# A change to a kernel

A Trainium2 kernel in raw Bass. Each change is traced through the code before it is run; then its result is given, and at the end why.

## The inputs

From the reference program:

~~~python
D_MODEL = 1024
BATCH = 1
SEQ = 256
DEPTH = 2
N_A_LAYERS = DEPTH // 2
N_B_LAYERS = DEPTH - N_A_LAYERS
HEAD_DIM = 64
MIX_WIDTH = D_MODEL
MAIN_WIDTH = 3 * MIX_WIDTH // 4
MEM_WIDTH = MIX_WIDTH // 4
CONV_CH = MAIN_WIDTH
CONV_K = 3
N_FOX_HEADS = MAIN_WIDTH // HEAD_DIM
FOX_WIDTH = N_FOX_HEADS * HEAD_DIM
N_MEM_HEADS = MEM_WIDTH // HEAD_DIM
N_MEM = 256
Q_BLOCK = 128
PEER_HEADS = 8
PEER_NKEYS = 128
PEER_N = PEER_NKEYS * PEER_NKEYS
PEER_DKEY = 256
PEER_HALF = PEER_DKEY // 2
PEER_TOPK = 16
PEER_CHUNK = 128
EPS = 1e-6
kernel_name = "yoco_shortconv_fox_memxattn_peer"
_drawn_inputs = setup_inputs
def setup_inputs(seed: int = 0) -> dict:
    key = jax.random.key(seed)
    ks = jax.random.split(key, 20)
    f32 = jnp.float32
    d = D_MODEL
    def nrm(k, shape, scale):
        return jax.random.normal(k, shape, f32) * scale
    def gain(k, shape):
        return 1.0 + 0.02 * jax.random.normal(k, shape, f32)
    return {
        "x": nrm(ks[0], (BATCH, SEQ, d), 1.0),
        "mem": nrm(ks[1], (BATCH, N_MEM, d), 1.0),
        "g_mix": gain(ks[2], (DEPTH, d)),
        "w_in_a": nrm(ks[3], (N_A_LAYERS, d, 3 * CONV_CH + MEM_WIDTH), d ** -0.5),
        "conv_w": nrm(ks[4], (N_A_LAYERS, CONV_K, CONV_CH), CONV_K ** -0.5),
        "w_in_b": nrm(ks[5], (N_B_LAYERS, d, FOX_WIDTH + MEM_WIDTH), d ** -0.5),
        "w_out": nrm(ks[6], (DEPTH, MIX_WIDTH, d), MIX_WIDTH ** -0.5),
        "g_mem": gain(ks[7], (DEPTH, d)),
        "w_mem_kv": nrm(ks[8], (DEPTH, d, 2 * MEM_WIDTH), d ** -0.5),
        "g_kv": gain(ks[9], (d,)),
        "w_kv": nrm(ks[10], (d, 2 * FOX_WIDTH + N_FOX_HEADS), d ** -0.5),
        "b_f": 2.0 + 0.1 * jax.random.normal(ks[11], (N_FOX_HEADS,), f32),
        "g_ffn": gain(ks[12], (DEPTH, d)),
        "peer_wq": nrm(ks[13], (DEPTH, d, PEER_HEADS * PEER_DKEY), d ** -0.5),
        "peer_keys": nrm(ks[14], (DEPTH, PEER_HEADS, 2, PEER_NKEYS, PEER_HALF), PEER_HALF ** -0.5),
        "peer_u": nrm(ks[15], (DEPTH, PEER_N, d), d ** -0.5),
        "peer_v": nrm(ks[16], (DEPTH, PEER_N, d), PEER_TOPK ** -0.5),
        "g_final": gain(ks[17], (d,)),
    }
def setup_inputs(seed=0):
    import zlib
    import numpy as np
    out = dict(_drawn_inputs(seed))
    spreads = {}
    factors = {'g_mem': 7.726, 'g_kv': 5.378, 'b_f': 4.577, 'g_final': 8.255, 'g_ffn': 3.56}
    for name, (base, spread) in spreads.items():
        noise = np.random.default_rng([zlib.crc32(name.encode()), seed]).standard_normal(out[name].shape)
        drawn = base * np.exp(spread * noise) if base else spread * noise
        out[name] = __import__('jax').numpy.asarray(drawn.astype(out[name].dtype))
    for name, factor in factors.items():
        out[name] = (out[name] * factor).astype(out[name].dtype)
    return out
~~~

## The kernel

This version passes the check below. Parts that the changes do not touch are left out, as marked.

~~~python
from contextlib import ExitStack
import concourse.bass as bass
from concourse import mybir
ALU = mybir.AluOpType
ACT = mybir.ActivationFunctionType
AX = mybir.AxisListType
F32 = mybir.dt.float32
U32 = mybir.dt.uint32
P = 128
D = 1024
KD = D // P
T = 256
NCH = T // P
DH = 64
CONV = 768
NB = CONV // P
NF = CONV // DH
CONV_K = 3
PC = 256
NPAIR = D // P
HEADS = 8
TOPK = 16
NKEY = 128
EPS = 1e-6
SCALE = DH ** -0.5
LOW = -3.0e38
G = 8
GROUPS = HEADS * TOPK // G
PHASES = 4
NT = 4
NT_START = 6
NW = 5
WARM_UP = 15
FOLDED = [7]
SUMMED = [s for s in range(G) if s not in FOLDED]
GP, GD = len(SUMMED), len(FOLDED)
LOOPED = GROUPS * PHASES - 2
LATE_FOLDED = {LOOPED: [1, 3, 5, 7], LOOPED + 1: [1, 3, 5, 6, 7]}
def folded(q):
    return LATE_FOLDED.get(q, FOLDED) if isinstance(q, int) else FOLDED
def summed(q):
    return [s for s in range(G) if s not in folded(q)]
def folds_before(q):
    late = range(LOOPED, q) if isinstance(q, int) else ()
    return (GD * LOOPED if late else GD * q) + sum(len(folded(n)) for n in late)
def sums_before(q):
    late = range(LOOPED, q) if isinstance(q, int) else ()
    return (GP * LOOPED if late else GP * q) + sum(len(summed(n)) for n in late)
ROUTE_PARTS = 2
def attention_pairs(ph):
    return list(range(NB, NPAIR)) if ph < 2 else list(range(NPAIR))
def make_schedule():
    def attn(ph, *ks):
        return [("attn", ph, k) for k in ks]
    def out(ph, *cols):
        return [("out", ph, i) for i in cols]
    def conv(c, *parts):
        return [("in", c, int(p[1]), p[0]) for p in parts]
    def rms(*step):
        return ("rms", step)
# ... lines 61 to 72 left out
    side = {(ph, g): [] for ph in range(PHASES) for g in range(GROUPS)}
# ... lines 74 to 88 left out
    for ph in (2, 3):
# ... lines 90 to 106 left out
    def queried(steps):
        return [x for s in steps for x in ([("query", *s[1:]), s] if s[0] == "route" else [s])]
# ... lines 109 to 111 left out
        for step in [s for s in side[key] if s[0] == "route" and s != ("route", 0, 1)]:
# ... lines 113 to 121 left out
def group_before(ph, g):
    return (ph, g - 1) if g else (ph - 1, GROUPS - 1)
PE_START, START, SIDE = make_schedule()
# ... lines 125 to 148 left out
        _, ph, k = step
# ... lines 150 to 159 left out
STEPS = PE_START + [s for ph in range(PHASES) for g in range(GROUPS) for s in SIDE[ph, g]]
TILES = [t for s in STEPS for t in step_tiles(s)]
TILE = {t: n for n, t in enumerate(TILES)}
def place_tiles():
    bank, turn, last = {}, {}, [-1] * NT_START
# ... lines 165 to 177 left out
        last[b] = n
# ... lines 179 to 182 left out
BANK, TURN, USES = place_tiles()
NOW = [("route", 0, 0), ("route", 0, 1)]
ROUTES = [s[1:] for s in STEPS if s[0] == "route"]
assert ROUTES == [s[1:] for s in STEPS if s[0] == "query"]
LAST_ROUTE = {ph: [r for r in ROUTES if r[0] == ph][-1] for ph in range(PHASES)}
# ... lines 188 to 200 left out
LAST_USE = {}
for _t in TILES:
    if piece_of(_t):
        LAST_USE[piece_of(_t)] = _t
HELD = [("c", 0), ("b", 0), ("u", 1), ("c", 1), ("b", 1), ("u", 2), ("c", 2), ("b", 2)]
GUEST = ("q", 0, 1)
PIECES = [p for p in LAST_USE if p not in HELD and p != GUEST]
PIECE = {t: n for n, t in enumerate(PIECES)}
for _n in range(NW, len(PIECES)):
    assert TILE[LAST_USE[PIECES[_n - NW]]] < min(TILE[t] for t in TILES if piece_of(t) == PIECES[_n])
def trunk(nc, x, mem, g_mix, w_in_a, conv_w, w_in_b, w_out, g_mem, w_mem_kv, g_kv, w_kv, b_f, g_ffn,
          peer_wq, peer_keys, peer_u, peer_v, g_final, out):
    u_rows = peer_u.rearrange("l n d -> (l n) d")
    v_rows = peer_v.rearrange("l n d -> (l n) d")
    NEXP = peer_u.shape[1]
# ... lines 216 to 221 left out
        w, col = {
            "mk": lambda: (w_mem_kv[key[1]], 0),
            "mv": lambda: (w_mem_kv[key[1]], PC),
            "u": lambda: (w_in_a[0], PC * key[1]),
            "c": lambda: (w_in_a[0], CONV + PC * key[1]),
            "b": lambda: (w_in_a[0], 2 * CONV + PC * key[1]),
# ... lines 228 to 235 left out
    with ExitStack() as ctx:
        def sb(name, shape, dt=F32):
            return ctx.enter_context(nc.sbuf_tensor(name, shape, dt))
        def sem(name):
            return ctx.enter_context(nc.semaphore(name))
        u_ring = sb("u_ring", [P, G, D])
        v_ring = sb("v_ring", [P, G, D])
        w_ring = sb("w_ring", [P, NW, KD * PC])
        xres = sb("xres", [P, NCH, D])
# ... lines 245 to 263 left out
        diag = sb("diag", [P, 2 * G, P])
        TAIL = CONV_K - 1
# ... lines 266 to 279 left out
        dots = sb("dots", [P, 2 * G])
        gelus = sb("gelus", [P, 2 * G])
        idx_all = sb("idx_all", [P, 2 * HEADS * TOPK], U32)
        gates = sb("gates", [P, 2, HEADS * TOPK])
# ... lines 284 to 299 left out
        GM, GMEM, GKV, CW = 0, 2 * KD, 4 * KD, 5 * KD
        NROW = CW + CONV_K * NB
        acc = ctx.enter_context(nc.psum_tensor("acc", [P, D], F32))
        xf = ctx.enter_context(nc.psum_tensor("xf", [P, D], F32))
        banks = [ctx.enter_context(nc.psum_tensor(f"tile{i}", [P, 512], F32)) for i in range(NT)]
# ... lines 305 to 312 left out
        u_landed = [sem(f"u_landed{i}") for i in range(G)]
        v_landed = [sem(f"v_landed{i}") for i in range(G)]
# ... lines 315 to 321 left out
        v_added = sem("v_added")
        v_folded = sem("v_folded")
        dot_done = sem("dot_done")
        gelu_done = sem("gelu_done")
        diag_made = sem("diag_made")
        acc_read = sem("acc_read")
# ... lines 328 to 338 left out
        gate_made = [sem(f"gate_made{i}") for i in range(2)]
# ... lines 340 to 343 left out
        act_done = sem("act_done")
        y_final = sem("y_final")
        out_stored = sem("out_stored")
        def bank(key):
            return banks[BANK[key]]
        def filled(eng, key):
            eng.wait_ge(tile_filled, TILE[key] + 1)
        def emptied(eng, key):
            eng.wait_ge(tile_emptied[BANK[key]], TURN[key] + 1)
        def empties(ins, key):
            ins.then_inc(tile_emptied[BANK[key]], 1)
        def piece(key):
            if key in HELD:
                n = HELD.index(key)
                ring = (u_ring, v_ring)[n // (G // 2)]
                at = 2 * (n % (G // 2))
                return ring[:, at:at + 2, :].rearrange("p a b -> p (a b)")
            if key == GUEST:
                return kv_buf[:, 0:KD * PC]
            return w_ring[:, PIECE[key] % NW, :]
        def piece_landed(eng, key):
            if key in HELD:
                eng.wait_ge(held_landed[HELD.index(key)], 16)
            elif key == GUEST:
                eng.wait_ge(guest_landed, 16)
            else:
                eng.wait_ge(w_landed[PIECE[key] % NW], 16 * (PIECE[key] // NW + 1))
        def heads_ready(ph, h):
            return HEADS * (ph // 2) + (HEADS if ph == 1 else h + 1)
        def rms_calls():
            n = {}
            for s in STEPS + [("final", 1)]:
                if s[0] == "rms":
                    n[s[1]] = len(n)
                elif s[0] == "final":
                    n[s] = len(n)
            return n
        RMS = rms_calls()
        XN = {}
# ... lines 383 to 389 left out
        XNPOS = {s: n for n, s in enumerate(XN)}
        PAIRS = [(ph, k) for ph in range(PHASES) for k in range(len(attention_pairs(ph)))]
        PAIR = {p: n for n, p in enumerate(PAIRS)}
        block = ctx.enter_context(nc.Block())
        @block.sync
        def _(sp):
            for c in range(NCH):
                sp.dma_start(xres[:, c, :], x[0, P * c:P * c + P, :]).then_inc(x_landed[c], 16)
            for at, src in ((GM, g_mix.rearrange("l (k p) -> (l k) p", p=P)),
                            (GMEM, g_mem.rearrange("l (k p) -> (l k) p", p=P)),
                            (GKV, g_kv.rearrange("(k p) -> k p", p=P)),
                            (CW, conv_w[0].rearrange("t (k p) -> (t k) p", p=P))):
                sp.dma_start(diag[at:at + src.shape[0], 0, :], src).then_inc(rows_landed, 16)
            def load_gain_row(src):
                sp.dma_start(gain_row[:, :], src.partition_broadcast(P)).then_inc(gain_row_landed, 16)
            for key in LAST_USE:
                src = weight_source(key)
                dst = piece(key).rearrange("p (a b) -> p a b", a=src.shape[1])
                if key in HELD:
                    sp.dma_start(dst, src).then_inc(held_landed[HELD.index(key)], 16)
                    continue
                if key == GUEST:
                    filled(sp, ("mv", 0))
                    sp.dma_start(dst, src).then_inc(guest_landed, 16)
                    continue
                n = PIECE[key]
                if n >= NW:
                    filled(sp, LAST_USE[PIECES[n - NW]])
                sp.dma_start(dst, src).then_inc(w_landed[n % NW], 16)
                if key == ("out", 0, 0):
                    load_gain_row(g_ffn[0])
                if key == ("mem", 1):
                    sp.dma_start(w_f[:, :, :], w_kv.rearrange("(k p) n -> p k n", p=P)[:, :, 2 * CONV:])\
                      .then_inc(wf_landed, 16)
                    sp.dma_start(b_f_row[:, :], b_f.partition_broadcast(P)).then_inc(wf_landed, 16)
                if key == ("q", 0, 4):
                    sp.wait_ge(xffn_made, 2)
                    load_gain_row(g_ffn[1])
            sp.wait_ge(xffn_made, PHASES)
            load_gain_row(g_final)
            for c in range(NCH):
                for n, half in enumerate((slice(0, D // 2), slice(D // 2, D))):
                    sp.wait_ge(y_final, 2 * c + n + 1)
                    sp.dma_start(out[0, P * c:P * c + P, half], xn[:, half]).then_inc(out_stored, 16)
            sp.wait_ge(out_stored, 32 * NCH)
        @block.gpsimd
        def _(pool):
            pool.memset(ident[:, :], 0.0).then_inc(consts_made, 1)
            pool.memset(tri8[:, :], -1.0 / SCALE).then_inc(consts_made, 1)
            pool.memset(causal[:, :], 0.0).then_inc(consts_made, 1)
            pool.iota(iota16[:, :], pattern=[[1, TOPK]], base=0, channel_multiplier=0,
                      allow_small_or_imprecise_dtypes=True).then_inc(consts_made, 1)
            pool.wait_ge(consts_made, 4)
            pool.affine_select(out=ident[:, :], in_=ident[:, :], compare_op=ALU.not_equal, fill=1.0, base=0,
                               pattern=[[-1, P]], channel_multiplier=1).then_inc(consts_made, 1)
            pool.affine_select(out=tri8[:, 0:P], in_=tri8[:, 0:P], compare_op=ALU.is_ge, fill=0.0, base=0,
                               pattern=[[1, P]], channel_multiplier=-1).then_inc(consts_made, 1)
            pool.affine_select(out=causal[:, :], in_=causal[:, :], compare_op=ALU.is_ge, fill=LOW, base=0,
                               pattern=[[-1, P]], channel_multiplier=1).then_inc(consts_made, 1)
            def gather(rows_, ring, q, s, landed):
                ph, g = divmod(q, GROUPS)
                col = (ph % 2) * P + G * g + s
                pool.indirect_dma_start(
                    ring[:, s, :], None, rows_[:, :],
                    bass.IndirectOffsetOnAxis(idx_all[:, col:col + 1], 0),
                    element_offset=(ph // 2) * NEXP * D).then_inc(landed[s], 16)
            def gather_u(q, s):
                ph, g = divmod(q, GROUPS)
                if s == 0:
                    pool.wait_ge(idx_made[ph % 2], heads_ready(ph, g // 2))
                if q:
                    pool.wait_ge(dot_done, G * (q - 1) + s + 1)
                else:
                    filled(pool, LAST_USE[HELD[s // 2]])
                gather(u_rows, u_ring, q, s, u_landed)
            def gather_v(q, s):
                if q == 0:
                    filled(pool, LAST_USE[HELD[(G + s) // 2]])
                elif s in folded(q - 1):
                    pool.wait_ge(v_folded, folds_before(q - 1) + folded(q - 1).index(s) + 1)
                else:
                    pool.wait_ge(v_added, sums_before(q - 1) + summed(q - 1).index(s) + 1)
                gather(v_rows, v_ring, q, s, v_landed)
            last = GROUPS * PHASES - 1
            for s in range(G):
                gather_u(0, s)
            for q in range(last):
                if q == last - 1:
                    for s in range(G):
                        gather_u(last, s)
                for s in range(G):
                    gather_v(q, s)
                    if q < last - 1:
                        gather_u(q + 1, s)
            for s in range(G):
                gather_v(last, s)
        @block.scalar
        def _(act):
            def group(q, par, ph, head):
                gate = gates[:, :, :].rearrange("p a n -> p (a n)")
                act.wait_ge(dot_done, G * q + G)
                act.wait_ge(gate_made[ph % 2], heads_ready(ph, head))
                if not (isinstance(q, int) and q < 2):
                    act.wait_ge(v_folded, folds_before(q - 1))
                act.activation(gelus[:, par * G:par * G + G], dots[:, par * G:par * G + G], ACT.Gelu)\
                   .then_inc(gelu_done, 1)
                act.wait_ge(gelu_done, q + 1)
                if not (isinstance(q, int) and q < 2):
                    act.wait_ge(v_added, sums_before(q - 1))
                col = (q % 32) * G if isinstance(q, int) else (q - 32) * G
                for s in range(G):
                    act.activation(gelus[:, par * G + s:par * G + s + 1], gelus[:, par * G + s:par * G + s + 1],
                                   ACT.Copy, scale=gate[:, col + s:col + s + 1]
                                   if isinstance(q, int) else gate[:, bass.ds(col + s, 1)])\
                       .then_inc(act_done, 1)
                act.wait_ge(act_done, G * q + G)
                for s in summed(q):
                    act.activation(diag[:, par * G + s, :], ident[:, :], ACT.Copy,
                                   scale=gelus[:, par * G + s:par * G + s + 1]).then_inc(diag_made, 1)
            def root(step):
                act.wait_ge(ms_made, RMS[step] + 1)
                act.activation(stat[:, 1:2], stat[:, 0:1], ACT.Sqrt).then_inc(rms_made, 1)
            def copy_tile(key, dst, src):
                filled(act, key)
                empties(act.activation(dst, src, ACT.Copy), key)
            def side(step):
# ... lines 516 to 548 left out
                elif kind == "forget":
                    act.wait_ge(fabs_made, step[1] + 1)
                    act.activation(fz[:, 2, :], fz[:, 1, :], ACT.Exp, scale=-1.0).then_inc(fexp_made, 1)
                elif kind == "qf":
                    _, c, i = step
# ... lines 554 to 593 left out
                elif kind == "query":
                    _, ph, h = step
                    filled(act, ("q", ph, h))
                    act.activation(q_rows[:, :], bank(("q", ph, h))[:, 0:PC], ACT.Copy).then_inc(q_copied, 1)
                elif kind == "route":
                    _, ph, h = step
# ... lines 600 to 603 left out
            def gate_exp(step):
                _, ph, h = step
                n = ROUTES.index((ph, h))
                act.wait_ge(best_made, n + 1)
                act.activation(gexp[:, :], best[:, :], ACT.Exp, bias=gstat[:, 0:1],
                               accum_out=gstat[:, 1:2]).then_inc(gexp_made, 1)
            def sides(steps):
                for step in steps:
                    side(step)
                for step in steps:
                    if step[0] == "route":
                        gate_exp(step)
# ... lines 616 to 620 left out
            for ph in range(PHASES - 1):
                for g in range(GROUPS):
                    group(GROUPS * ph + g, g % 2, ph, g // 2)
                    sides(SIDE[ph, g])
            base = GROUPS * (PHASES - 1)
            for g in range(2):
                group(base + g, g, PHASES - 1, 0)
                sides(SIDE[PHASES - 1, g])
            with act.Fori(1, GROUPS // 2 - 1) as i:
                for par in range(2):
                    group(i * 2 + (base + par), par, PHASES - 1, i)
            for q in (LOOPED, LOOPED + 1):
                group(q, q % 2, PHASES - 1, GROUPS // 2 - 1)
            root(("final", 1))
        @block.tensor
        def _(pe):
            order = iter(TILES)
            def take(key):
                assert next(order) == key, key
                if TURN[key]:
                    pe.wait_ge(tile_emptied[BANK[key]], TURN[key])
                return banks[BANK[key]]
            def same_bank(key):
                assert next(order) == key, key
                return bank(key)
            def done(ins):
                ins.then_inc(tile_filled, 1)
            def project(out_ap, lhs, rhs):
                for k in range(KD):
                    ins = pe.matmul(out_ap, lhs(k), rhs(k), start=(k == 0), stop=(k == KD - 1))
                return ins
            def columns_out(key, src, width):
                t = take(key)[:, 0:2 * width].rearrange("p (a b) -> p a b", a=2)
                w = piece(piece_of(key)).rearrange("p (k n) -> p k n", k=KD)
                piece_landed(pe, piece_of(key))
                for a in range(2):
                    ins = project(t[:, a, :], lambda k: w[:, k, P * a:P * a + P], src)
                done(ins)
            def tokens_out(key, src):
                t = take(key)
                w = piece(piece_of(key)).rearrange("p (k n) -> p k n", k=KD)
                piece_landed(pe, piece_of(key))
                done(project(t[:, 0:PC], src, lambda k: w[:, k, :]))
            def transposes(key, blocks):
                t = take(key)
                for i, b in enumerate(blocks):
                    ins = pe.transpose(t[:, P * i:P * i + P], b, ident[:, :])
                done(ins)
            def group(q, par, first=False):
                for n_, s in enumerate(summed(q)):
                    pe.wait_ge(diag_made, sums_before(q) + n_ + 1)
                    pe.wait_ge(v_landed[s], 16 * q + 16)
                    for n in range(2):
                        ins = pe.matmul(acc[:, 512 * n:512 * n + 512], diag[:, par * G + s, :],
                                        v_ring[:, s, 512 * n:512 * n + 512], start=(first and s == 0), stop=False,
                                        skip_group_check=True)
                    ins.then_inc(v_added, 1)
            def side(step):
                kind = step[0]
# ... lines 680 to 836 left out
            for ph in range(PHASES - 1):
                for g in range(GROUPS):
                    for step in SIDE[ph, g]:
                        side(step)
                    if g == 0 and ph:
                        pe.wait_ge(acc_read, ph)
                    group(GROUPS * ph + g, g % 2, first=(g == 0))
            base = GROUPS * (PHASES - 1)
            for g in range(2):
                for step in SIDE[PHASES - 1, g]:
                    side(step)
                if g == 0:
                    pe.wait_ge(acc_read, PHASES - 1)
                group(base + g, g, first=(g == 0))
            with pe.Fori(1, GROUPS // 2 - 1) as i:
                for par in range(2):
                    group(i * 2 + (base + par), par)
            for q in (LOOPED, LOOPED + 1):
                group(q, q % 2)
        @block.vector
        def _(dve):
            links = [0]
            def link(ins):
                settle(mark(ins))
            def mark(ins):
                ins.then_inc(dve_done, 1)
                links[0] += 1
                return links[0]
            def settle(at):
                dve.wait_ge(dve_done, at)
            def routes_of(steps):
                for step in steps:
                    if step[0] == "route" and step not in NOW:
                        yield from route(*step[1:])
            def group(q, par, ph, between=iter(()), q_first=False):
                if not (isinstance(q, int) and q < 2):
                    dve.wait_ge(gelu_done, q - 1)
                for s in range(G):
                    dve.wait_ge(u_landed[s], 16 * q + 16)
                    dve.tensor_tensor_reduce(u_ring[:, s, :], u_ring[:, s, :], xf[:, :], 1.0, 0.0,
                                             ALU.mult, ALU.add, dots[:, par * G + s:par * G + s + 1])\
                       .then_inc(dot_done, 1)
                    if s in FOLDED and not (isinstance(q, int) and (q == 0 or q > LOOPED)):
                        fold(q - 1, 1 - par, (ph - 1 if q_first else ph) % 2, s)
                    for _ in range(ROUTE_PARTS if s else 0):
                        next(between, None)
                for _ in between:
                    pass
            def place_row(ph):
                if ph:
                    dve.wait_ge(dot_done, G * GROUPS * ph)
                else:
                    for i in range(NT, NT_START):
                        dve.wait_ge(tile_emptied[i], USES[i])
                dve.tensor_copy(xf[:, :], xffn[:, ph % 2, :]).then_inc(xf_made, 1)
                dve.wait_ge(xf_made, ph + 1)
            def fold(q, par, c, s):
                row = xres[:, c, :]
                dve.wait_ge(act_done, G * q + G)
                dve.wait_ge(v_landed[s], 16 * q + 16)
                if not (isinstance(q, int) and q == 0):
                    dve.wait_ge(v_folded, folds_before(q) + folded(q).index(s))
                dve.scalar_tensor_tensor(out=row, in0=v_ring[:, s, :], scalar=gelus[:, par * G + s:par * G + s + 1],
                                         in1=row, op0=ALU.mult, op1=ALU.add).then_inc(v_folded, 1)
            def read_sum(ph):
                q = GROUPS * (ph + 1)
                dve.wait_ge(v_added, sums_before(q))
                row = xres[:, ph % 2, :]
                if ph < PHASES - 1:
                    dve.wait_ge(v_folded, folds_before(q))
                dve.tensor_tensor(row, acc[:, :], row, ALU.add).then_inc(acc_read, 1)
                dve.wait_ge(acc_read, ph + 1)
            def fold_late():
                for q in (LOOPED, LOOPED + 1):
                    for s in folded(q):
                        if (q, s) == (LOOPED + 1, 6):
                            dve.wait_ge(v_folded, folds_before(q) + folded(q).index(s))
                            read_sum(PHASES - 1)
                        fold(q, q % 2, 1, s)
                dve.wait_ge(v_folded, folds_before(LOOPED + 2))
            def inverse_rms(step, src, scratch):
                link(dve.tensor_tensor_reduce(scratch, src, src, 1.0, 0.0, ALU.mult, ALU.add, stat[:, 3:4]))
                dve.tensor_scalar(stat[:, 0:1], stat[:, 3:4], 1.0 / D, EPS, ALU.mult, ALU.add).then_inc(ms_made, 1)
                dve.wait_ge(rms_made, RMS[step] + 1)
                link(dve.reciprocal(stat[:, 2:3], stat[:, 1:2]))
            def normalize(step, src):
                n = XNPOS[step]
                if n:
                    filled(dve, list(XN.values())[n - 1])
                inverse_rms(step, src, xn[:, :])
                dve.tensor_scalar(xn[:, :], src, stat[:, 2:3], None, ALU.mult).then_inc(xn_made, 1)
            def gained(key, dst, col):
                t = bank(key)[:, :].rearrange("p (a b) -> p a b", a=4)
                return dve.tensor_tensor(dst, t, gainT[:, col:col + 4].unsqueeze(2).to_broadcast([P, 4, P]),
                                         ALU.mult)
            def start_norm(step):
# ... lines 933 to 942 left out
                elif kind == "ffn":
# ... lines 944 to 951 left out
                    dve.scalar_tensor_tensor(out=rows_, in0=xres[:, ph % 2, :], scalar=stat[:, 2:3],
                                             in1=gain_row[:, :], op0=ALU.mult, op1=ALU.mult).then_inc(xffn_made, 1)
                    dve.wait_ge(xffn_made, ph + 1)
            def side(step):
                kind = step[0]
                if kind == "consts":
                    dve.memset(conv_in[:, :, 0:TAIL], 0.0)
                    filled(dve, ("gains",))
                    empties(dve.tensor_copy(gainT[:, 0:NROW], bank(("gains",))[:, 0:NROW]), ("gains",))
                    emptied(dve, ("gains",))
                elif kind == "rms":
                    start_norm(step[1])
                elif kind == "xnorm":
                    c = step[1]
                    for i in range(2):
                        key = ("xT", c, i)
                        filled(dve, key)
                        empties(gained(key, hT[:, 4 * i:4 * i + 4, P * c:P * c + P], GM + 4 * i), key)
                elif kind == "mem_rows":
                    _, l, c = step
                    if l:
                        filled(dve, LAST_USE[GUEST])
                    for i in range(2):
                        key = ("mT", l, c, i)
                        filled(dve, key)
                        empties(gained(key, memT[:, 4 * i:4 * i + 4, P * c:P * c + P], GMEM + KD * l + 4 * i), key)
                elif kind == "norm":
                    c = step[1]
                    filled(dve, ("qf", 0, 3) if c else ("b", 1, NB // 2 - 1))
                    for i in range(2):
                        key = ("nT", c, i)
                        filled(dve, key)
                        gained(key, hT[:, 4 * i:4 * i + 4, 0:P], GKV + 4 * i)
                        empties(gained(key, hT[:, 4 * i:4 * i + 4, P:2 * P], GM + KD + 4 * i), key)
                elif kind == "in":
                    convolve(*step[1:])
                elif kind == "forget":
                    forget(step[1])
                elif kind == "attn":
                    if step[2] < len(attention_pairs(step[1])):
                        softmax(*step[1:])
                elif kind == "out":
                    _, ph, i = step
                    filled(dve, step)
                    part = xres[:, ph % 2, PC * i:PC * i + PC]
                    empties(dve.tensor_tensor(part, part, bank(step)[:, 0:PC], ALU.add), step)
                elif kind == "ffn":
                    ph = step[1]
                    if ph >= 2:
                        filled(dve, ("q", *LAST_ROUTE[ph - 2]))
                    for i in range(2):
                        key = ("fT", ph, i)
                        filled(dve, key)
                        empties(dve.tensor_copy(fT[:, ph % 2, 4 * i:4 * i + 4, :],
                                                bank(key)[:, :].rearrange("p (a b) -> p a b", a=4)), key)
                elif kind == "route" and step in NOW:
                    for _ in route(*step[1:]):
                        pass
                elif kind == "final":
                    finish(step[1])
# ... lines 1012 to 1097 left out
            def route(ph, h):
# ... lines 1099 to 1163 left out
                if ph >= 2:
                    for s in range(G):
                        dve.wait_ge(v_landed[s], 16 * GROUPS * (ph - 1))
                col = (ph % 2) * P + TOPK * h
                dve.scalar_tensor_tensor(out=idx_all[:, col:col + TOPK], in0=picked[:, 0, :], scalar=float(NKEY),
                                         in1=picked[:, 1, :], op0=ALU.mult, op1=ALU.add).then_inc(idx_made[ph % 2], 1)
                yield
                dve.wait_ge(gexp_made, n + 1)
# ... lines 1172 to 1174 left out
                if ph >= 2:
                    dve.wait_ge(act_done, G * GROUPS * (ph - 1))
                dve.tensor_scalar(gates[:, ph % 2, TOPK * h:TOPK * h + TOPK], gexp[:, :], gstat[:, 2:3], None,
                                  ALU.mult).then_inc(gate_made[ph % 2], 1)
            def finish(c):
                if c:
                    dve.wait_ge(out_stored, 32)
                else:
                    filled(dve, ("nT", 1, 1))
                inverse_rms(("final", c), xres[:, c, :], xn[:, :])
                dve.wait_ge(gain_row_landed, 48)
                for half in (slice(0, D // 2), slice(D // 2, D)):
                    dve.scalar_tensor_tensor(out=xn[:, half], in0=xres[:, c, half], scalar=stat[:, 2:3],
                                             in1=gain_row[:, half], op0=ALU.mult, op1=ALU.mult).then_inc(y_final, 1)
            dve.wait_ge(consts_made, 7)
            for step in START:
                side(step)
            for ph in range(PHASES - 1):
                place_row(ph)
                for g in range(GROUPS):
                    group(GROUPS * ph + g, g % 2, ph, routes_of(SIDE.get(group_before(ph, g), [])), g == 0)
                    if g == 0 and ph:
                        read_sum(ph - 1)
                    for step in SIDE[ph, g]:
                        side(step)
            last = PHASES - 1
            base = GROUPS * last
            place_row(last)
            for g in range(2):
                group(base + g, g, last, routes_of(SIDE[group_before(last, g)]), g == 0)
                if g == 0:
                    read_sum(last - 1)
                for step in SIDE[last, g]:
                    side(step)
            with dve.Fori(1, GROUPS // 2 - 1) as i:
                for par in range(2):
                    group(i * 2 + (base + par), par, last)
            for q in (LOOPED, LOOPED + 1):
                group(q, q % 2, last)
            fold_late()
            finish(1)
_INS = ["x", "mem", "g_mix", "w_in_a", "conv_w", "w_in_b", "w_out", "g_mem", "w_mem_kv", "g_kv", "w_kv", "b_f",
        "g_ffn", "peer_wq", "peer_keys", "peer_u", "peer_v", "g_final"]
def kernel(**inputs):
# ... lines 1219 to 1224 left out
    for name in _INS:
        a = _np.ascontiguousarray(inputs[name])
        arrays[f"in_{name}_dram"] = a
        args.append(nc.dram_tensor(f"in_{name}_dram", a.shape, _mybir.dt.from_np(a.dtype), kind="ExternalInput").ap())
    shape = inputs["x"].shape
    args.append(nc.dram_tensor("out_dram", shape, _mybir.dt.float32, kind="ExternalOutput").ap())
# ... lines 1231 to 1234 left out
~~~

## The check

Each version is built for the chip and then run in the instruction-level simulator with its race detector on. The run must end, and the outputs must be finite and agree with the reference within bounds. A version can fail by a data race, a semaphore race, a deadlock, NaN or inf, wrong values, a read of memory that it has not written, or a refusal by the build. The simulator fills memory that was never written with NaN and refuses most reads of bytes that still belong to an earlier tile.

## Change 1, to the kernel above

~~~diff
--- before.py
+++ after.py
@@ -32,20 +32,24 @@
 NW = 5
 WARM_UP = 15
 FOLDED = [7]
-SUMMED = [s for s in range(G) if s not in FOLDED]
-GP, GD = len(SUMMED), len(FOLDED)
-LOOPED = GROUPS * PHASES - 2
-LATE_FOLDED = {LOOPED: [1, 3, 5, 7], LOOPED + 1: [1, 3, 5, 6, 7]}
+NU, NV = 6, 10
+NQ = GROUPS * PHASES
+LAST2 = NQ - 2
+BUSY = [*range(0, 4), *range(GROUPS, GROUPS + 10), *range(2 * GROUPS, 2 * GROUPS + 10)]
+BUSY_FOLDED = [2, 5, 7]
+LATE_FOLDED = {LAST2: [1, 3, 5, 7], LAST2 + 1: [1, 3, 5, 6, 7]}
 def folded(q):
-    return LATE_FOLDED.get(q, FOLDED) if isinstance(q, int) else FOLDED
+    return BUSY_FOLDED if q in BUSY else LATE_FOLDED.get(q, FOLDED)
 def summed(q):
     return [s for s in range(G) if s not in folded(q)]
 def folds_before(q):
-    late = range(LOOPED, q) if isinstance(q, int) else ()
-    return (GD * LOOPED if late else GD * q) + sum(len(folded(n)) for n in late)
+    return sum(len(folded(n)) for n in range(q))
 def sums_before(q):
-    late = range(LOOPED, q) if isinstance(q, int) else ()
-    return (GP * LOOPED if late else GP * q) + sum(len(summed(n)) for n in late)
+    return sum(len(summed(n)) for n in range(q))
+def u_place(q, s):
+    return (G * q + s) % NU, 16 * ((G * q + s) // NU + 1)
+def v_place(q, s):
+    return (G * q + s) % NV, 16 * ((G * q + s) // NV + 1)
 ROUTE_PARTS = 2
 def attention_pairs(ph):
     return list(range(NB, NPAIR)) if ph < 2 else list(range(NPAIR))
@@ -238,8 +242,8 @@
             return ctx.enter_context(nc.sbuf_tensor(name, shape, dt))
         def sem(name):
             return ctx.enter_context(nc.semaphore(name))
-        u_ring = sb("u_ring", [P, G, D])
-        v_ring = sb("v_ring", [P, G, D])
+        u_ring = sb("u_ring", [P, NU, D])
+        v_ring = sb("v_ring", [P, NV, D])
         w_ring = sb("w_ring", [P, NW, KD * PC])
         xres = sb("xres", [P, NCH, D])
         xffn = sb("xffn", [P, 2, D])
@@ -310,8 +314,8 @@
         w_landed = [sem(f"w_landed{i}") for i in range(NW)]
         held_landed = [sem(f"held_landed{i}") for i in range(len(HELD))]
         guest_landed = sem("guest_landed")
-        u_landed = [sem(f"u_landed{i}") for i in range(G)]
-        v_landed = [sem(f"v_landed{i}") for i in range(G)]
+        u_landed = [sem(f"u_landed{i}") for i in range(NU)]
+        v_landed = [sem(f"v_landed{i}") for i in range(NV)]
         consts_made = sem("consts_made")
         tile_filled = sem("tile_filled")
         tile_emptied = [sem(f"tile_emptied{i}") for i in range(NT_START)]
@@ -355,8 +359,7 @@
         def piece(key):
             if key in HELD:
                 n = HELD.index(key)
-                ring = (u_ring, v_ring)[n // (G // 2)]
-                at = 2 * (n % (G // 2))
+                ring, at = (u_ring, 2 * n) if 2 * n < NU else (v_ring, 2 * n - NU)
                 return ring[:, at:at + 2, :].rearrange("p a b -> p (a b)")
             if key == GUEST:
                 return kv_buf[:, 0:KD * PC]
@@ -446,62 +449,69 @@
                                pattern=[[1, P]], channel_multiplier=-1).then_inc(consts_made, 1)
             pool.affine_select(out=causal[:, :], in_=causal[:, :], compare_op=ALU.is_ge, fill=LOW, base=0,
                                pattern=[[-1, P]], channel_multiplier=1).then_inc(consts_made, 1)
-            def gather(rows_, ring, q, s, landed):
+            def gather(rows_, row, q, s, landed):
                 ph, g = divmod(q, GROUPS)
                 col = (ph % 2) * P + G * g + s
                 pool.indirect_dma_start(
-                    ring[:, s, :], None, rows_[:, :],
+                    row, None, rows_[:, :],
                     bass.IndirectOffsetOnAxis(idx_all[:, col:col + 1], 0),
-                    element_offset=(ph // 2) * NEXP * D).then_inc(landed[s], 16)
-            def gather_u(q, s):
+                    element_offset=(ph // 2) * NEXP * D).then_inc(landed, 16)
+            def gather_u(n):
+                q, s = divmod(n, G)
                 ph, g = divmod(q, GROUPS)
                 if s == 0:
                     pool.wait_ge(idx_made[ph % 2], heads_ready(ph, g // 2))
-                if q:
-                    pool.wait_ge(dot_done, G * (q - 1) + s + 1)
+                if n >= NU:
+                    pool.wait_ge(dot_done, n - NU + 1)
                 else:
-                    filled(pool, LAST_USE[HELD[s // 2]])
-                gather(u_rows, u_ring, q, s, u_landed)
-            def gather_v(q, s):
-                if q == 0:
-                    filled(pool, LAST_USE[HELD[(G + s) // 2]])
-                elif s in folded(q - 1):
-                    pool.wait_ge(v_folded, folds_before(q - 1) + folded(q - 1).index(s) + 1)
+                    filled(pool, LAST_USE[HELD[n // 2]])
+                gather(u_rows, u_ring[:, n % NU, :], q, s, u_landed[n % NU])
+            def gather_v(n):
+                q, s = divmod(n, G)
+                if n < NV:
+                    filled(pool, LAST_USE[HELD[(NU + n) // 2]])
                 else:
-                    pool.wait_ge(v_added, sums_before(q - 1) + summed(q - 1).index(s) + 1)
-                gather(v_rows, v_ring, q, s, v_landed)
-            last = GROUPS * PHASES - 1
-            for s in range(G):
-                gather_u(0, s)
-            for q in range(last):
-                if q == last - 1:
-                    for s in range(G):
-                        gather_u(last, s)
-                for s in range(G):
-                    gather_v(q, s)
-                    if q < last - 1:
-                        gather_u(q + 1, s)
-            for s in range(G):
-                gather_v(last, s)
+                    qq, ss = divmod(n - NV, G)
+                    if ss in folded(qq):
+                        pool.wait_ge(v_folded, folds_before(qq) + folded(qq).index(ss) + 1)
+                    else:
+                        pool.wait_ge(v_added, sums_before(qq) + summed(qq).index(ss) + 1)
+                gather(v_rows, v_ring[:, n % NV, :], q, s, v_landed[n % NV])
+            early = G - NU
+            total = G * NQ
+            for n in range(NU):
+                gather_u(n)
+            for n in range(early):
+                gather_v(n)
+            for n in range(NU, NU + 2 * early):
+                gather_u(n)
+            for n in range(early, total - 2 * G):
+                gather_v(n)
+                gather_u(n + G)
+            for n in range(total - G, total - early):
+                gather_u(n)
+            for n in range(early):
+                gather_v(total - 2 * G + n)
+                gather_u(total - early + n)
+            for n in range(total - 2 * G + early, total):
+                gather_v(n)
         @block.scalar
         def _(act):
-            def group(q, par, ph, head):
-                gate = gates[:, :, :].rearrange("p a n -> p (a n)")
+            def group(q):
+                ph, g = divmod(q, GROUPS)
+                par = q % 2
                 act.wait_ge(dot_done, G * q + G)
-                act.wait_ge(gate_made[ph % 2], heads_ready(ph, head))
-                if not (isinstance(q, int) and q < 2):
+                act.wait_ge(gate_made[ph % 2], heads_ready(ph, g // 2))
+                if q >= 2:
                     act.wait_ge(v_folded, folds_before(q - 1))
                 act.activation(gelus[:, par * G:par * G + G], dots[:, par * G:par * G + G], ACT.Gelu)\
                    .then_inc(gelu_done, 1)
                 act.wait_ge(gelu_done, q + 1)
-                if not (isinstance(q, int) and q < 2):
+                if q >= 2:
                     act.wait_ge(v_added, sums_before(q - 1))
-                col = (q % 32) * G if isinstance(q, int) else (q - 32) * G
                 for s in range(G):
                     act.activation(gelus[:, par * G + s:par * G + s + 1], gelus[:, par * G + s:par * G + s + 1],
-                                   ACT.Copy, scale=gate[:, col + s:col + s + 1]
-                                   if isinstance(q, int) else gate[:, bass.ds(col + s, 1)])\
-                       .then_inc(act_done, 1)
+                                   ACT.Copy, scale=gates[:, ph % 2, G * g + s:G * g + s + 1]).then_inc(act_done, 1)
                 act.wait_ge(act_done, G * q + G)
                 for s in summed(q):
                     act.activation(diag[:, par * G + s, :], ident[:, :], ACT.Copy,
@@ -618,19 +628,9 @@
             act.wait_ge(table_loaded, 1)
             for step in START:
                 sides([step])
-            for ph in range(PHASES - 1):
-                for g in range(GROUPS):
-                    group(GROUPS * ph + g, g % 2, ph, g // 2)
-                    sides(SIDE[ph, g])
-            base = GROUPS * (PHASES - 1)
-            for g in range(2):
-                group(base + g, g, PHASES - 1, 0)
-                sides(SIDE[PHASES - 1, g])
-            with act.Fori(1, GROUPS // 2 - 1) as i:
-                for par in range(2):
-                    group(i * 2 + (base + par), par, PHASES - 1, i)
-            for q in (LOOPED, LOOPED + 1):
-                group(q, q % 2, PHASES - 1, GROUPS // 2 - 1)
+            for q in range(NQ):
+                group(q)
+                sides(SIDE[divmod(q, GROUPS)])
             root(("final", 1))
         @block.tensor
         def _(pe):
@@ -666,14 +666,15 @@
                 for i, b in enumerate(blocks):
                     ins = pe.transpose(t[:, P * i:P * i + P], b, ident[:, :])
                 done(ins)
-            def group(q, par, first=False):
+            def group(q):
                 for n_, s in enumerate(summed(q)):
                     pe.wait_ge(diag_made, sums_before(q) + n_ + 1)
-                    pe.wait_ge(v_landed[s], 16 * q + 16)
+                    at, landed = v_place(q, s)
+                    pe.wait_ge(v_landed[at], landed)
                     for n in range(2):
-                        ins = pe.matmul(acc[:, 512 * n:512 * n + 512], diag[:, par * G + s, :],
-                                        v_ring[:, s, 512 * n:512 * n + 512], start=(first and s == 0), stop=False,
-                                        skip_group_check=True)
+                        ins = pe.matmul(acc[:, 512 * n:512 * n + 512], diag[:, (q % 2) * G + s, :],
+                                        v_ring[:, at, 512 * n:512 * n + 512], start=(q % GROUPS == 0 and s == 0),
+                                        stop=False, skip_group_check=True)
                     ins.then_inc(v_added, 1)
             def side(step):
                 kind = step[0]
@@ -834,25 +835,13 @@
             pe.wait_ge(consts_made, 7)
             for step in PE_START:
                 side(step)
-            for ph in range(PHASES - 1):
-                for g in range(GROUPS):
-                    for step in SIDE[ph, g]:
-                        side(step)
-                    if g == 0 and ph:
-                        pe.wait_ge(acc_read, ph)
-                    group(GROUPS * ph + g, g % 2, first=(g == 0))
-            base = GROUPS * (PHASES - 1)
-            for g in range(2):
-                for step in SIDE[PHASES - 1, g]:
+            for q in range(NQ):
+                ph, g = divmod(q, GROUPS)
+                for step in SIDE[ph, g]:
                     side(step)
-                if g == 0:
-                    pe.wait_ge(acc_read, PHASES - 1)
-                group(base + g, g, first=(g == 0))
-            with pe.Fori(1, GROUPS // 2 - 1) as i:
-                for par in range(2):
-                    group(i * 2 + (base + par), par)
-            for q in (LOOPED, LOOPED + 1):
-                group(q, q % 2)
+                if g == 0 and ph:
+                    pe.wait_ge(acc_read, ph)
+                group(q)
         @block.vector
         def _(dve):
             links = [0]
@@ -868,16 +857,17 @@
                 for step in steps:
                     if step[0] == "route" and step not in NOW:
                         yield from route(*step[1:])
-            def group(q, par, ph, between=iter(()), q_first=False):
-                if not (isinstance(q, int) and q < 2):
+            def group(q, between):
+                if q >= 2:
                     dve.wait_ge(gelu_done, q - 1)
                 for s in range(G):
-                    dve.wait_ge(u_landed[s], 16 * q + 16)
-                    dve.tensor_tensor_reduce(u_ring[:, s, :], u_ring[:, s, :], xf[:, :], 1.0, 0.0,
-                                             ALU.mult, ALU.add, dots[:, par * G + s:par * G + s + 1])\
+                    at, landed = u_place(q, s)
+                    dve.wait_ge(u_landed[at], landed)
+                    dve.tensor_tensor_reduce(u_ring[:, at, :], u_ring[:, at, :], xf[:, :], 1.0, 0.0,
+                                             ALU.mult, ALU.add, dots[:, (q % 2) * G + s:(q % 2) * G + s + 1])\
                        .then_inc(dot_done, 1)
-                    if s in FOLDED and not (isinstance(q, int) and (q == 0 or q > LOOPED)):
-                        fold(q - 1, 1 - par, (ph - 1 if q_first else ph) % 2, s)
+                    if 0 < q <= LAST2 and s in folded(q - 1):
+                        fold(q - 1, s)
                     for _ in range(ROUTE_PARTS if s else 0):
                         next(between, None)
                 for _ in between:
@@ -890,13 +880,16 @@
                         dve.wait_ge(tile_emptied[i], USES[i])
                 dve.tensor_copy(xf[:, :], xffn[:, ph % 2, :]).then_inc(xf_made, 1)
                 dve.wait_ge(xf_made, ph + 1)
-            def fold(q, par, c, s):
-                row = xres[:, c, :]
+            def fold(q, s):
+                row = xres[:, (q // GROUPS) % 2, :]
+                at, landed = v_place(q, s)
                 dve.wait_ge(act_done, G * q + G)
-                dve.wait_ge(v_landed[s], 16 * q + 16)
-                if not (isinstance(q, int) and q == 0):
-                    dve.wait_ge(v_folded, folds_before(q) + folded(q).index(s))
-                dve.scalar_tensor_tensor(out=row, in0=v_ring[:, s, :], scalar=gelus[:, par * G + s:par * G + s + 1],
+                dve.wait_ge(v_landed[at], landed)
+                n = folds_before(q) + folded(q).index(s)
+                if n:
+                    dve.wait_ge(v_folded, n)
+                col = (q % 2) * G + s
+                dve.scalar_tensor_tensor(out=row, in0=v_ring[:, at, :], scalar=gelus[:, col:col + 1],
                                          in1=row, op0=ALU.mult, op1=ALU.add).then_inc(v_folded, 1)
             def read_sum(ph):
                 q = GROUPS * (ph + 1)
@@ -907,13 +900,13 @@
                 dve.tensor_tensor(row, acc[:, :], row, ALU.add).then_inc(acc_read, 1)
                 dve.wait_ge(acc_read, ph + 1)
             def fold_late():
-                for q in (LOOPED, LOOPED + 1):
+                for q in (LAST2, LAST2 + 1):
                     for s in folded(q):
-                        if (q, s) == (LOOPED + 1, 6):
+                        if (q, s) == (LAST2 + 1, 6):
                             dve.wait_ge(v_folded, folds_before(q) + folded(q).index(s))
                             read_sum(PHASES - 1)
-                        fold(q, q % 2, 1, s)
-                dve.wait_ge(v_folded, folds_before(LOOPED + 2))
+                        fold(q, s)
+                dve.wait_ge(v_folded, folds_before(NQ))
             def inverse_rms(step, src, scratch):
                 link(dve.tensor_tensor_reduce(scratch, src, src, 1.0, 0.0, ALU.mult, ALU.add, stat[:, 3:4]))
                 dve.tensor_scalar(stat[:, 0:1], stat[:, 3:4], 1.0 / D, EPS, ALU.mult, ALU.add).then_inc(ms_made, 1)
@@ -1162,8 +1155,10 @@
                 yield
                 settle(at)
                 if ph >= 2:
-                    for s in range(G):
-                        dve.wait_ge(v_landed[s], 16 * GROUPS * (ph - 1))
+                    gathered = G * GROUPS * (ph - 1)
+                    for k in range(gathered - NV, gathered):
+                        slot, landed = v_place(*divmod(k, G))
+                        dve.wait_ge(v_landed[slot], landed)
                 col = (ph % 2) * P + TOPK * h
                 dve.scalar_tensor_tensor(out=idx_all[:, col:col + TOPK], in0=picked[:, 0, :], scalar=float(NKEY),
                                          in1=picked[:, 1, :], op0=ALU.mult, op1=ALU.add).then_inc(idx_made[ph % 2], 1)
@@ -1189,28 +1184,15 @@
             dve.wait_ge(consts_made, 7)
             for step in START:
                 side(step)
-            for ph in range(PHASES - 1):
-                place_row(ph)
-                for g in range(GROUPS):
-                    group(GROUPS * ph + g, g % 2, ph, routes_of(SIDE.get(group_before(ph, g), [])), g == 0)
-                    if g == 0 and ph:
-                        read_sum(ph - 1)
-                    for step in SIDE[ph, g]:
-                        side(step)
-            last = PHASES - 1
-            base = GROUPS * last
-            place_row(last)
-            for g in range(2):
-                group(base + g, g, last, routes_of(SIDE[group_before(last, g)]), g == 0)
+            for q in range(NQ):
+                ph, g = divmod(q, GROUPS)
                 if g == 0:
-                    read_sum(last - 1)
-                for step in SIDE[last, g]:
+                    place_row(ph)
+                group(q, routes_of(SIDE.get(group_before(ph, g), [])))
+                if g == 0 and ph:
+                    read_sum(ph - 1)
+                for step in SIDE[ph, g]:
                     side(step)
-            with dve.Fori(1, GROUPS // 2 - 1) as i:
-                for par in range(2):
-                    group(i * 2 + (base + par), par, last)
-            for q in (LOOPED, LOOPED + 1):
-                group(q, q % 2, last)
             fold_late()
             finish(1)
 _INS = ["x", "mem", "g_mix", "w_in_a", "conv_w", "w_in_b", "w_out", "g_mem", "w_mem_kv", "g_kv", "w_kv", "b_f",
~~~

### Trace

1. Hunks in order.
- Constants: `NU, NV = 6, 10`, `NQ = 64`, `LAST2 = 62`. `BUSY` holds groups 0-3, 16-25 and 32-41, which fold `[2, 5, 7]`. `folds_before` and `sums_before` become plain sums. `u_place` and `v_place` are new.
- Rings: `u_ring` 8 to 6 rows, `v_ring` 8 to 10; landing semaphores follow.
- `piece`: new split of HELD weights over the rings.
- gpsimd: gathers indexed by flat n, new issue order.
- scalar, tensor and vector `group`: all groups unrolled, Fori loops removed.
- `fold`, `fold_late`: places from `v_place`, row from q.
- `route`: the `v_landed` waits before `idx_all` is rewritten.

2. Space and HELD. The rings total 16 rows before and after, so nothing grows, and the landing semaphores stay at 16. `ring, at = (u_ring, 2 * n) if 2 * n < NU else (v_ring, 2 * n - NU)`: n=0,1,2 give u rows 0, 2, 4; n=3..7 give v rows 0, 2, 4, 6, 8, the last slice being 8:10 of 10. The first gathers wait on `HELD[n // 2]` for u (0..2) and `HELD[(NU + n) // 2]` for v (n=0 gives 3, n=9 gives 7). Each gathered row waits for the last matmul on the piece it covers.

3. Gather coverage. u: 0..5; 6..9; then n+8 for n=2..495, giving 10..503; 504..509; 510, 511. v: 0, 1; 2..495; 496, 497; 498..511. Every index occurs once and in order. `u_place` and `n % NU` agree: n=6 is slot 0, value 32; n=511 is slot 1, value 16*86=1376. For v, n=511 is slot 1, value 832.

4. Can a gather overwrite a row in use? u(n) waits `dot_done, n - NU + 1`, the completion of dot n-6, which is the only reader and in-place writer of that slot. v(n) waits on row n-10: v(10) waits on (0,0), summed, `v_added` >= 1; v(12) on (0,2), folded, `v_folded` >= 1; v(507) on 497=(62,1), first in its late list. PE increments in `summed` order and DVE folds in ascending s, so the counts name the right row. Two gathers into one slot are separated by a consumer that waited for the landing, so no landing value has two possible makers.

5. Start-up deadlock? Order is u0-5, v0, v1, u6-9. DVE group 0 needs u6 and u7, which now sit behind v0 and v1, whose wait is HELD[3]. Formerly `filled(pool, LAST_USE[HELD[s // 2]])` with s=6,7 waited on the same HELD[3], so the dependency is not new. u9 waits for four dots, available in group 0. v2 then waits HELD[4], formerly the wait of v(0,0), ahead of the group-1 u rows in both orders. u8 needs the index of head 0 only, already made.

6. Middle trip, q=20 (folds 19: 2, 5, 7). Before the dot of u(162), s=2, the queue has issued v(154), which fold(19,2) needs: v(154) comes after u(161), whose wait is dot 155. v(154) waits for row 144=(18,0), summed by PE group 18. u(167) follows v(159), which waits for row 149=(18,5), a fold done by DVE in group 19. No wait reaches forward to PE group 19 or DVE work after s=2.

7. The fold now stops DVE at s=2 instead of s=7. Does `dve.wait_ge(act_done, G * q + G)` for group q-1 need anything later on DVE? Scalar group q-1 needs the dots of q-1 (complete), its gates (`gate_made`, from routes that DVE has already run), folds up to q-3 and sums up to q-3. Ahead of it on scalar are the sides of q-2; their `gate_exp` needs routes that DVE drains inside group q-1 by `for _ in between: pass`. The gate_exp calls of SIDE[q-1] come after scalar group q-1. The wait can be met from work already issued. The bodies of route and side are partly left out; the printed order puts all DVE parts of q-2 earlier.

8. A PE side at q that waits on DVE's side at q needs DVE group q finished, hence rows up to u(8q+7) and v(8q-1). The latter requires consumption of 8q-11, in group q-2, which PE finished before SIDE[q]. This closes for the smaller u ring too, since u(8q+7) waits only for dot 8q+1.

9. Index wait: u(8q+8) waits for a head whose route may run in DVE group q. Issued before it are all u rows to 8q+7 and v to 8q, enough for every dot of group q and every fold of q-1. The route can therefore proceed.

10. `route` for ph=2: `gathered` = 128, k=118..127, covering all ten slots; for ph=3, k=246..255. Each value also counts the slot's earlier gathers. Is v(127) issuable if the route runs in group 16? It follows u(134), which waits `dot_done` >= 129, the s=0 dot of group 16; route parts run only for s >= 1. The u readers of the old index were waited for by DVE's own dots. The new names `slot`, `landed`, `gathered` do not overwrite the printed `n` or `at`.

11. gelus, diag and dots. Scalar group q waits `folds_before(q - 1)` and `sums_before(q - 1)`, so the columns of q-2 are consumed; for q=2 that is 3 folds, all made in DVE group 1. The dots are guarded by `gelu_done, q - 1`. The gate column `gates[:, ph % 2, G * g + s]` equals the former `(q % 32) * G + s`.

12. Accumulation. s=0 is summed in all fold lists, so `start=(q % GROUPS == 0 and s == 0)` fires once per bank per phase, both halves of `acc`. The Trainium skill on PSUM says a first matmul clears the bits of its 2 KiB bank and later ones add; each half is one bank. PE still waits `acc_read, ph` first, and `read_sum` waits all sums and folds of the phase.

13. Residual rows. fold(15, 7) in group 16 writes row 0, as (15//16)%2=0; then read_sum(0) adds into it. The VectorE page warns that a same-engine read after write needs a semaphore: fold (0,5) waits `v_folded` 1, (0,7) waits 2, and so on. Only (0,2) has none, with its row's earlier writes followed by the phase's rms and the xffn wait.

14. Tail. u504-509 precede v496; u509 needs dot 503, the last of group 62, whose folds of 61 need v up to 495, issued. Group 63 has no folds. v507, v509 and v511 wait for folds (62,1), (62,3), (62,5), which `fold_late` makes first from v497, v499, v501. PE's group 63 sums 0, 2, 4 end at v508; read_sum stands before fold (63,6), after v509 was folded. The final wait is `folds_before(NQ)`. No cycle.

15. Unrolled driver. Phase 3 now visits SIDE for g >= 2; every key exists, while the contents come from make_schedule, left out. The earlier phase-3 loops ran sides only for g < 2 although STEPS lists them all, so those lists would be empty if the tile count held. `SIDE.get` covers (−1, 15).

16. Weighing: no failing path was found. The riskiest access is the v gather into a row that DVE folds at an earlier s; `pool.wait_ge(v_folded, folds_before(qq) + folded(qq).index(ss) + 1)` closes it. What remains is waits in unseen side code. The forecast is that the run should end with agreeing values.

Verdict before the run: it passes the check (chance of passing: 88 in 100).

### Result

The version passed the check. It also gave the right result on a Trainium2 chip.

## Why change 1 passed

A near version deadlocked:

~~~text
DeadlockException: Deadlock detected!
simulate(): machine quiescent with 16 timeline(s) still parked — deadlock:
  Core 0: DVE waits for ACT, ACT waits for DVE.
  Core 0: DVE is stuck at I-11669 (Reciprocal, kernel.py:1167): gexp_made (Sem162) is 17 and must be >= 128. ACT I-5258 (Activation, kernel.py:618) would add 1, but ACT is stuck at it; 14 more instructions would add to it. What has yet to be added would bring it only to 32.
  Core 0: ACT is stuck at I-5258 (Activation, kernel.py:618): best_made (Sem161) is 17 and must be >= 18. DVE I-11708 (Max, kernel.py:1131) would add 1, but comes 31 instructions after I-11669, where DVE is stuck; 14 more instructions would add to it.
[cut]
~~~

From that version to this one:

~~~diff
--- before.py
+++ after.py
@@ -1157,7 +1157,7 @@
                 if ph >= 2:
                     gathered = G * GROUPS * (ph - 1)
-                    for n in range(gathered - NV, gathered):
-                        at, landed = v_place(*divmod(n, G))
-                        dve.wait_ge(v_landed[at], landed)
+                    for k in range(gathered - NV, gathered):
+                        slot, landed = v_place(*divmod(k, G))
+                        dve.wait_ge(v_landed[slot], landed)
                 col = (ph % 2) * P + TOPK * h
                 dve.scalar_tensor_tensor(out=idx_all[:, col:col + TOPK], in0=picked[:, 0, :], scalar=float(NKEY),
~~~

The route hunk is where this change could most easily have broken. It rewrites a loop inside `route`, and code after the loop still uses an earlier local: `dve.wait_ge(gexp_made, n + 1)`. In this version the loop binds only `k`, `slot` and `landed`, and `gathered` stands outside it, so `n` keeps its value.

The near version wrote `for n in range(gathered - NV, gathered)`. For phase 2, `gathered` is 8·16·1 = 128, so the loop leaves n = 127 and the wait becomes 128, the number in the message. `gexp_made` stood at 17, and all increments still to come would reach only 32, one for each of 4·8 routes. DVE therefore stayed there. The next `best_made` increment lay 31 instructions later on DVE, and ACT's `gate_exp` waited for it. That closes the cycle DVE, ACT, DVE.

The near version also bound `at`. The printed `settle(at)` stands before that loop; whether the left-out lines use `at` again cannot be seen, and the message does not blame it. The deciding rule comes from the code: a Python loop variable rebinds the enclosing function's local. The message confirms it.

The ring waits also hold: `dot_done, n - NU + 1`, and the `v_folded` or `v_added` wait on row n - 10, each name the consumer of the old row.

The trace in hindsight. The forecast was right. Step 10 decided it: the new names "do not overwrite the printed `n` or `at`".

Step 5 is false in "ahead of the group-1 u rows in both orders": u8 and u9 belong to group 1 and are now issued before v2; v2 precedes only u10 onward. Step 8 is false in "in group q-2, which PE finished" for busy groups: row 8q-11 is (q-2, 5), which is folded there by DVE during group q-1. It is still consumed before DVE's side at q, so the conclusion stands. Step 9 is false at the tail in "v to 8q": u504, the case q=62, is issued after v495 and before v496, which is still enough for every fold of group 61. Step 12 is false for the last phase in "waits all sums and folds of the phase": `if ph < PHASES - 1:` skips the fold wait there, and `fold_late` itself waits for the folds up to (63, 5) before `read_sum`, while (63, 6) and (63, 7) are folded after it.

Steps 7, 8 and 15 leaned on left-out side or schedule code, and step 10 took group 16 as a possible place for the route. The pass settles those doubts for this run, and the given chip result was also right.

To carry over. When a change adds a loop inside a long builder function, check each name the loop binds against later uses in that function, above all names that form semaphore targets such as `n + 1`.
